# Gated linear attention and pooling mixer with top-4 mixture-of-experts layer

A Trainium2 kernel in raw Bass, and a series of changes to it. Each change is traced through the code, then its result is given.

The kernel runs three phases: `mixer` handles sixteen prompt tiles and one sample tile and routes tokens to experts, `experts` works through the routed rows in chunks of 320, and `final` normalises the result. Each phase gives each engine that it uses its own program, and inside a phase hand-written semaphores order the engines. `Event` wraps a semaphore that rises `per` times a trip, so `wait(eng, t, k)` asks for t * per + k. In `experts`, the tensor engine multiplies weights split into high and low parts, the vector and scalar engines form the gated activation and the rows in `osb`, and the pool engine gathers token rows and adds the finished rows of the previous chunk to `y`.

## The inputs

The reference program's inputs, by name, type and shape:

~~~text
x_prompt: float32 [1, 2048, 1024]
x_sample: float32 [8, 8, 1024]
state_gla: float32 [1, 8, 4, 64, 128]
state_pool: float32 [1, 8, 15, 512]
norm1: float32 [1, 1024]
w_in: float32 [1, 1024, 2064]
w_gk2: float32 [1, 16, 256]
b_gk: float32 [1, 256]
gla_norm: float32 [1, 128]
w_pool: float32 [1, 4, 128, 128]
pool_scale: float32 [1, 512]
w_o: float32 [1, 1024, 1024]
norm2: float32 [1, 1024]
w_router: float32 [1, 1024, 32]
b_router: float32 [1, 32]
w_gate_up: float32 [1, 32, 1024, 2048]
b_gate_up: float32 [1, 32, 2048]
w_down: float32 [1, 32, 1024, 1024]
b_down: float32 [1, 32, 1024]
final_norm: float32 [1024]
~~~

## The kernel

This version passes the check below. Parts that the changes do not touch are left out, as marked.

~~~python
from contextlib import ExitStack
import numpy as np
import concourse.bass as bass
from concourse import mybir
F32 = mybir.dt.float32
F32R = mybir.dt.float32r
I32 = mybir.dt.int32
U32 = mybir.dt.uint32
ALU = mybir.AluOpType
ACT = mybir.ActivationFunctionType
AX = mybir.AxisListType.X
P = 128
D = 1024
KD = D // P
SEQ = 2048
NSEQ, LSEQ = 8, 8
NS = NSEQ * LSEQ
PT = SEQ // P
NT = PT + 1
TOK = SEQ + NS
H, DK, DV = 4, 64, 128
QK = H * DK
VW = H * DV
RANK = 16
GATE_DIV = 16.0
C = 64
NC = P // C
PW = 512
NG = 4
BUF = 15
O_Q, O_K, O_V, O_OG, O_GLR, O_U = 0, QK, 2 * QK, 2 * QK + VW, 2 * QK + 2 * VW, 2 * QK + 2 * VW + RANK
IN_COLS = O_U + PW
NE = 32
TOPK = 4
FF = D
EPS = 1e-5
LIMIT = 7.0
ALPHA = 1.702
CHUNK = 320
SUBS = [(0, 128), (128, 128), (256, 64)]
CPE = -(-TOK // CHUNK)
REGION = CPE * CHUNK
SLOTS = NE * REGION
MAXC = TOK * TOPK // CHUNK + NE
NTAB = 64
ROWS = TOK + CHUNK
PIECE = 4096
assert MAXC + 1 <= NTAB
def constants():
# ... lines 50 to 54 left out
    c["scan_p"] = np.tile((np.arange(P) % C != 0).astype(np.float32), (P, 2))
    c["scan_s"] = np.tile((np.arange(NS) % LSEQ != 0).astype(np.float32), (P, 2))
    c["causal_p"] = np.tile((np.arange(C)[None, :] >= (p % C)[:, None]).astype(np.int32), (1, H))
    j, i = np.arange(NS)[:, None], np.arange(NS)[None, :]
    c["causal_s"] = np.tile(((i >= j) & (i // LSEQ == j // LSEQ)).astype(np.int32), (1, H))
    c["seq_of"] = (np.arange(NS)[:, None] // LSEQ == np.arange(NSEQ)[None, :]).astype(np.float32)
    c["expert_no"] = np.tile(np.arange(NE, dtype=np.float32), (P, TOPK))
# ... lines 62 to 64 left out
    c["inv_first"] = np.tile(first.astype(np.float32).reshape(1, -1), (P, 1))
    c["inv_rest"] = np.tile(np.repeat(1.0 / w, BUF).astype(np.float32)[None, :], (P, 1))
# ... lines 67 to 71 left out
class Event:
    def __init__(self, ctx, nc, name, per=1):
        self.sem = ctx.enter_context(nc.semaphore(name))
        self.per = per
    def done(self, ins):
        ins.then_inc(self.sem, 1)
    def wait(self, eng, t, k=None):
        if isinstance(t, int) and t < 0:
            return
        eng.wait_ge(self.sem, t * self.per + (self.per if k is None else k))
class Tile:
    def __init__(self, pair, par, kind="p"):
        self.t = pair * 2 + par
        self.pair, self.par, self.kind = pair, par, kind
        self.n = P if kind == "p" else NS
        self.static = isinstance(self.t, int)
def mixer(nc, I, O, X, tab, ctab, eps_rows):
    with ExitStack() as ctx:
        def sb(name, shape, dt=F32):
            return ctx.enter_context(nc.sbuf_tensor(name, shape, dt))
        def sem(name):
            return ctx.enter_context(nc.semaphore(name))
        def ev(name, per=1):
            return Event(ctx, nc, name, per)
        bank = [ctx.enter_context(nc.psum_tensor(f"bank{b}", [P, 512], F32)) for b in range(8)]
# ... lines 97 to 173 left out
        os_new = vs[1][0:NS, :]
        w_sem, wo_sem, c_sem = sem("w_loaded"), sem("wo_loaded"), sem("consts_loaded")
        init_sem = sem("dram_init")
        x_in = [sem("x_in0"), sem("x_in1")]
        y_st, h_st = [sem("y_stored0")], [sem("h_stored0")]
        slot_st = [sem("slots_scattered0"), sem("slots_scattered1")]
        old_st = sem("states_stored")
        s0_in = sem("sampled_states_loaded")
        no_sem = sem("chunk_numbers_loaded")
        memo = ev("cleared")
        E = {n: ev(n, per) for n, per in dict(
# ... lines 185 to 187 left out
            AT=1, kdT=1, ATs=2, kdTz=2, Sp=2, Pc=2, Pt=4, Sm=2, S=2, zp=1, zpe=1, o=1, os=1, osq=1,
# ... lines 189 to 191 left out
        s_misc = ev("sample_steps")
        s_misc2 = ev("sample_inputs_kept")
        s_S8, s_P8, s_T8 = ev("s_S8"), ev("s_P8"), ev("s_T8")
        s_tab = ev("table_steps")
        s_cnt = ev("counted")
        s_old, s_olde, s_newt, s_newe, s_pnt, s_pne = (ev(n) for n in (
            "old_rows_turned", "old_rows_kept", "new_rows_turned", "new_rows_kept",
            "prompt_rows_turned", "prompt_rows_kept"))
        N_W, N_C = 8, 16
        block = ctx.enter_context(nc.Block())
        xp, xs = I["x_prompt"][0], I["x_sample"].rearrange("b l d -> (b l) d")
        def rows_of(ap, T):
            return ap[SEQ:TOK, :] if T.kind == "s" else ap[bass.ds(T.t * P, P), :]
        def wv(E_, eng, T, k=None, back=0):
            E[E_].wait(eng, T.t - back, k)
        def waitx(eng, T):
            eng.wait_ge(x_in[T.par], T.pair * 16 + 16)
        @block.sync
        def _(sp):
            def c_load(dst, src):
                sp.dma_start(dst, src).then_inc(c_sem, 16)
            def load_x(T):
                if T.t > 1:
                    sp.wait_ge(y_st[0], 16 * (T.t - 1))
                wv("h", sp, T, back=2)
                src = xs if T.kind == "s" else xp[bass.ds(T.t * P, P), :]
                sp.dma_start(x[T.par][0:T.n, :], src).then_inc(x_in[T.par], 16)
            def store(T):
                wv("x1", sp, T)
                sp.dma_start(rows_of(X["y"], T), x[T.par][0:T.n, :]).then_inc(y_st[0], 16)
                wv("h", sp, T)
                sp.dma_start(rows_of(X["h"], T), h[0:T.n, :]).then_inc(h_st[0], 16)
            load_x(Tile(0, 0))
            c_load(n1[:, :], I["norm1"].partition_broadcast(P))
# ... lines 226 to 255 left out
            for t in range(2):
                store(Tile(0, t))
                load_x(Tile(1, t))
            with sp.Fori(1, PT // 2 - 1) as i:
                for t in range(2):
                    store(Tile(i, t))
                    sp.wait_ge(y_st[0], 16 * (i * 2 + t + 1))
                    wv("h", sp, Tile(i, t))
                    sp.dma_start(x[t][:, :], xp[bass.ds((i * 2 + t + 2) * P, P), :]).then_inc(x_in[t], 16)
            store(Tile(PT // 2 - 1, 0))
            load_x(Tile(PT // 2, 0, "s"))
            store(Tile(PT // 2 - 1, 1))
            E["S"].wait(sp, PT - 1)
            for c in range(2):
                sp.dma_start(O["gla_p"][0, 0].rearrange("(a c) k v -> c k a v", c=2)[c],
                             S[c * DK:(c + 1) * DK, :, :]).then_inc(old_st, 16)
            s_pne.wait(sp, 0)
            sp.dma_start(O["pool_p"][0, 0], last_rows).then_inc(old_st, 16)
            E["og"].wait(sp, PT)
            sg_in = I["state_gla"][0].rearrange("b (a c) k v -> c k b a v", c=2)
            for c in range(2):
                for a in range(2):
                    sp.dma_start(S0[c * DK:(c + 1) * DK, :, a, :], sg_in[c, :, :, a, :]).then_inc(s0_in, 16)
            sp.dma_start(chunk_no, I["chunk_no"]).then_inc(no_sem, 16)
            store(Tile(PT // 2, 0, "s"))
            s_newe.wait(sp, 0)
            for b in range(NSEQ):
                sp.dma_start(O["pool_s"][0, b, BUF - LSEQ:BUF, :],
                             os_new[b * LSEQ:(b + 1) * LSEQ, :]).then_inc(old_st, 16)
            s_S8.wait(sp, 0, NSEQ)
            sg_out = O["gla_s"][0].rearrange("b (a c) k v -> c k b a v", c=2)
            for c in range(2):
                for a in range(2):
                    sp.dma_start(sg_out[c, :, :, a, :], S0[c * DK:(c + 1) * DK, :, a, :]).then_inc(old_st, 16)
            sp.wait_ge(old_st, 16 * (1 + 2 + 1 + NSEQ + 4))
            sp.wait_ge(y_st[0], 16 * NT)
            sp.wait_ge(h_st[0], 16 * NT)
            sp.wait_ge(init_sem, 48)
            sp.wait_ge(slot_st[0], 64 * ((NT + 1) // 2))
            sp.wait_ge(slot_st[1], 64 * (NT // 2))
        @block.tensor
        def _(pe):
            B = bank
            def turn(src, b, ks, n, e):
                for q, k in enumerate(ks):
                    ins = pe.transpose(B[b][:, q * n:(q + 1) * n], src[0:n, k * P:(k + 1) * P], ident[0:n, 0:n])
                E[e].done(ins)
            def proj_T(b, cols, n, e, m=P):
                for q, c0 in enumerate(cols):
                    for k in range(KD):
                        ins = pe.matmul(B[b][0:m, q * n:(q + 1) * n], w_in[:, k, c0:c0 + m], xT[:, k, 0:n],
                                        start=(k == 0), stop=(k == KD - 1))
                E[e].done(ins)
            def proj(b, c0, n, e):
                for k in range(KD):
                    ins = pe.matmul(B[b][0:n, :], xT[:, k, 0:n], w_in[:, k, c0:c0 + 512],
                                    start=(k == 0), stop=(k == KD - 1))
                E[e].done(ins)
            def f_turn(T):
                wv("xn", pe, T)
                wv("vse", pe, T, back=1)
                turn(xn, 0, range(4), T.n, "trA")
                wv("sg", pe, T, back=1)
                turn(xn, 1, range(4, 8), T.n, "trB")
            def f_glr(T):
                wv("xTe", pe, T)
                wv("zz", pe, T, back=1)
                proj_T(7, [O_GLR], T.n, "glr", RANK)
            def f_qk(T):
                wv("qks", pe, T, back=1)
                proj_T(2, [O_Q, O_Q + P, O_K, O_K + P], T.n, "qk")
            def f_z(T):
                wv("glrs", pe, T)
                for a in range(2):
                    ins = pe.matmul(B[7][:, a * T.n:(a + 1) * T.n], w_gk[:, a * P:(a + 1) * P],
                                    glrs[:, 0:T.n], start=True, stop=True)
                E["z"].done(ins)
            def f_u(T):
                wv("uxe", pe, T, back=1)
                proj_T(3, [O_U + g * P for g in range(NG)], T.n, "u")
            def f_v(T):
                proj(0, O_V, T.n, "v")
            def f_og(T):
                proj(1, O_OG, T.n, "og")
# ... lines 340 to 362 left out
            def m_inter(T, c):
                for a in range(H):
                    ins = pe.matmul(B[5][c * C:(c + 1) * C, a * DV:(a + 1) * DV],
                                    qdz[T.par][:, a, c * C:(c + 1) * C], Sp[c][:, a // 2, :],
                                    start=False, stop=(a == H - 1), skip_group_check=True)
                if c == NC - 1:
                    E["o"].done(ins)
            def m_P(T, c):
                wv("kdTz", pe, T)
                if c == 0:
                    wv("ohr", pe, T, back=1)
                else:
                    wv("Pt", pe, T, 2)
                for a in range(2):
# ... lines 377 to 379 left out
            def m_pool(T):
                wv("dT", pe, T)
                wv("kdTz", pe, T)
                for g in range(NG):
                    ins = pe.matmul(B[4][:, g * T.n:(g + 1) * T.n], w_pool[:, g, :], dT[T.par][:, g, 0:T.n],
                                    start=True, stop=True)
                E["zp"].done(ins)
# ... lines 387 to 404 left out
            def b_hT(T):
                wv("h", pe, T)
                turn(h, 6, range(4), T.n, "hA")
                turn(h, 4, range(4, 8), T.n, "hB")
            def b_router(T):
                wv("hTe", pe, T)
                for k in range(KD):
                    ins = pe.matmul(B[5][0:T.n, 0:NE], hT[:, k, 0:T.n], w_r[:, k, :],
                                    start=(k == 0), stop=(k == KD - 1))
                E["lgp"].done(ins)
            def b_rank(T):
                wv("sel", pe, T)
                pe.matmul(B[6][0:T.n, 0:NE], before[0:T.n, 0:T.n], sel[0:T.n, :], start=True, stop=False)
                wv("selsum", pe, T, back=1)
                ins = pe.matmul(B[6][0:T.n, 0:NE], ones[:, 0:T.n], selsum[:, :], start=False, stop=True)
                E["rank"].done(ins)
# ... lines 421 to 428 left out
            def back(T):
# ... lines 430 to 440 left out
                b_rank(T)
            pe.wait_ge(c_sem, 16 * N_CONST)
            pe.wait_ge(w_sem, 16 * 4)
            pe.wait_ge(wo_sem, 16 * 3)
            memo.wait(pe, 0, 7)
            for t in range(2):
                front(Tile(0, t))
                back(Tile(0, t))
            with pe.Fori(1, PT // 2) as i:
                for t in range(2):
                    front(Tile(i, t))
                    back(Tile(i, t))
            E["hTe"].wait(pe, PT - 1)
            for g in range(NG):
                ins = pe.transpose(B[4][0:BUF, g * P:(g + 1) * P], ux[1][:, g, P:P + BUF], ident[:, :])
            s_pnt.done(ins)
            T = Tile(PT // 2, 0, "s")
# ... lines 458 to 462 left out
            front(T)
            E["uxe"].wait(pe, PT)
            s_olde.wait(pe, 0)
            for g in range(NG):
# ... lines 467 to 511 left out
            b_rank(T)
            E["selsum"].wait(pe, PT)
            E["ohr"].wait(pe, PT)
            s_cnt.done(pe.matmul(B[6][:, 0:NE], ones[:, :], selsum[:, :], start=True, stop=True))
        @block.scalar
        def _(act):
            B = bank
            def f_ss(T):
                waitx(act, T)
                wv("trB", act, T, back=1)
                E["ss1"].done(act.activation(xn[0:T.n, :], x[T.par][0:T.n, :], ACT.Square,
                                             accum_out=ss1[0:T.n, :]))
            def f_xT(T):
                for half, e in enumerate(("trA", "trB")):
# ... lines 526 to 528 left out
                    E["xTe"].done(act.activation(
                        xT[:, 4 * half:4 * half + 4, 0:T.n],
                        B[half][:, 0:4 * T.n].rearrange("p (k n) -> p k n", k=4), ACT.Copy))
            def f_glr(T):
                wv("glr", act, T)
                E["glrs"].done(act.activation(glrs[:, 0:T.n], B[7][0:RANK, 0:T.n], ACT.Copy))
            def f_qk(T):
                wv("qk", act, T)
                wv("kd", act, T, back=1)
                E["qks"].done(act.activation(qks[:, :, 0:T.n], B[2][:, 0:4 * T.n].rearrange(
                    "p (k n) -> p k n", k=4), ACT.Copy))
            def f_gate(T):
                wv("az", act, T)
                E["e1"].done(act.activation(e1[:, 0:2 * T.n], az[:, 0:2 * T.n], ACT.Exp, scale=-1.0))
                wv("e1", act, T)
                E["l1"].done(act.activation(l1[:, 0:2 * T.n], e1[:, 0:2 * T.n], ACT.Ln, bias=1.0))
            def f_u(T):
                wv("u", act, T)
                src = B[3][:, 0:4 * T.n]
                if T.kind == "p":
                    wv("dT", act, T, back=2)
                    wv("hist", act, T, back=1)
                    E["uxe"].done(act.activation(ux[T.par][:, :, BUF:], src.rearrange("p (g n) -> p g n", g=NG),
                                                 ACT.Copy))
                else:
                    s_misc2.done(act.activation(uxs[:, :, :, BUF:], src.rearrange(
                        "p (g s l) -> p g s l", g=NG, l=LSEQ), ACT.Copy))
                    E["uxe"].done(act.activation(uc[:, :, :], src.rearrange("p (g n) -> p g n", g=NG), ACT.Copy))
            def f_v(T):
                wv("v", act, T)
                wv("Pc", act, T, back=2)
                E["vse"].done(act.activation(vs[T.par][0:T.n, :], B[0][0:T.n, :], ACT.Copy))
            def f_og(T):
                wv("og", act, T)
                E["eog"].done(act.activation(eog[0:T.n, :], B[1][0:T.n, :], ACT.Exp, scale=-1.0))
            def f_decay(T):
                wv("Dm", act, T)
                wv("qdz", act, T, back=1)
                E["eqk"].done(act.activation(eq[:, 0:2 * T.n], Dm[:, 0:2 * T.n], ACT.Exp, scale=1 / GATE_DIV))
                wv("kd", act, T, back=1)
                E["eqk"].done(act.activation(ek[:, 0:2 * T.n], Dm[:, 0:2 * T.n], ACT.Exp, scale=-1 / GATE_DIV))
            def f_small(T):
                wv("Pt", act, T, back=2)
                Gc = G[:, :].rearrange("p (q c) -> p q c", c=C)
                E["esm"].done(act.activation(esm[T.par][:, 0, :], Gc[:, :, C // 2 - 1], ACT.Exp, scale=1 / GATE_DIV))
                E["esm"].done(act.activation(esm[T.par][:, 1, :], Gc[:, :, C - 1], ACT.Exp, scale=1 / GATE_DIV))
                wv("lr", act, T)
                E["esm"].done(act.activation(esm[T.par][:, 2, :], lr[:, :], ACT.Exp, scale=1 / GATE_DIV))
            def m_os(T):
                wv("o", act, T)
                wv("on", act, T, back=1)
                E["os"].done(act.activation(os_[0:T.n, :], B[5][0:T.n, :], ACT.Copy))
            def m_pool(T):
                wv("zp", act, T)
                wv("mix", act, T, back=1)
                E["zpe"].done(act.activation(cat[:, NG:, 0:T.n], B[4][:, 0:4 * T.n].rearrange(
                    "p (g n) -> p g n", g=NG), ACT.Copy))
            def m_oT(T):
                wv("oT", act, T)
                E["oTe"].done(act.activation(cat[:, 0:H, 0:T.n], B[6][:, 0:4 * T.n].rearrange(
                    "p (g n) -> p g n", g=H), ACT.Copy, scale=glan[:, 0:1]))
            def b_ss(T):
                wv("x1", act, T)
                wv("hB", act, T, back=1)
                if not (T.static and T.t == 0):
                    act.wait_ge(h_st[0], T.t * 16)
                E["ss2"].done(act.activation(h[0:T.n, :], x[T.par][0:T.n, :], ACT.Square, accum_out=ss2[0:T.n, :]))
            def b_hT(T):
                for half, e in enumerate(("hA", "hB")):
                    wv(e, act, T)
                    b = (6, 4)[half]
                    E["hTe"].done(act.activation(hT[:, 4 * half:4 * half + 4, 0:T.n],
                                                 B[b][:, 0:4 * T.n].rearrange("p (k n) -> p k n", k=4), ACT.Copy))
            def b_gates(T):
                wv("ng", act, T)
                E["e4"].done(act.activation(e4[0:T.n, :], top[0:T.n, 0:TOPK], ACT.Exp, bias=ng[0:T.n, 0:1],
                                            accum_out=sum4[0:T.n, :]))
            def front(T):
                f_ss(T)
                f_xT(T)
                f_glr(T)
# ... lines 610 to 616 left out
            def back(T):
                m_pool(T)
                m_os(T)
                m_oT(T)
                b_ss(T)
                b_hT(T)
                b_gates(T)
            act.wait_ge(c_sem, 16 * N_CONST)
            for t in range(2):
                front(Tile(0, t))
                back(Tile(0, t))
            with act.Fori(1, PT // 2) as i:
                for t in range(2):
                    front(Tile(i, t))
                    back(Tile(i, t))
            s_pnt.wait(act, 0)
            E["on1"].wait(act, PT - 1)
            s_pne.done(act.activation(last_rows.rearrange("r (g c) -> r g c", g=NG), B[4][0:BUF, :].rearrange("r (g c) -> r g c", g=NG),
                                      ACT.Copy))
            s_old.wait(act, 0)
            s_olde.done(act.activation(uxs[:, :, :, 0:BUF], B[4][:, 0:480].rearrange(
                "p (g s r) -> p g s r", g=NG, s=NSEQ), ACT.Copy))
            T = Tile(PT // 2, 0, "s")
            f_ss(T)
# ... lines 641 to 652 left out
            s_newt.wait(act, 0)
            s_newe.done(act.activation(os_new, B[4][0:NS, :], ACT.Copy))
            m_os(T)
            m_pool(T)
# ... lines 657 to 661 left out
        def _(dve):
            B = bank
            def tt(e, out, a, b, op):
                E[e].done(dve.tensor_tensor(out, a, b, op))
# ... lines 666 to 673 left out
            def f_gate(T):
# ... lines 675 to 685 left out
                wv("gk", dve, T)
                mask = scan_p if T.kind == "p" else scan_s
                wv("esm", dve, T, back=1)
                E["G"].done(dve.tensor_tensor_scan(G[:, 0:n2_], mask[:, 0:n2_], gk[:, 0:n2_], 0.0,
# ... lines 690 to 697 left out
            def f_og(T):
                wv("eog", dve, T)
                E["dog"].done(dve.tensor_scalar(dog[0:T.n, :], eog[0:T.n, :], 1.0, None, ALU.add))
                wv("dog", dve, T)
                E["rog"].done(dve.reciprocal(dog[0:T.n, :], dog[0:T.n, :]))
                wv("rog", dve, T)
                tt("sg", sg[T.par][0:T.n, :], B[1][0:T.n, :], dog[0:T.n, :], ALU.mult)
# ... lines 705 to 728 left out
            def small(T, k, c, s=slice(0, P)):
                return esm[T.par][s, k, c::NC].unsqueeze(2).to_broadcast([s.stop - s.start, 2, DV])
            def m_Sp(T, c):
                if c == 0:
                    wv("esm", dve, T)
                    wv("S", dve, T, back=1)
                else:
                    wv("S", dve, T, 1)
                tt("Sp", Sp[c][:, :, :], S[:, :, :], small(T, 0, c), ALU.mult)
# ... lines 738 to 763 left out
            def b_x1(T):
                for half in range(2):
                    c = slice(half * 512, (half + 1) * 512)
                    wv("mix", dve, T, half + 1)
                    tt("x1", x[T.par][0:T.n, c], B[4 + half][0:T.n, :], x[T.par][0:T.n, c], ALU.add)
            def b_h(T):
                wv("ss2", dve, T)
                E["ms2"].done(dve.tensor_scalar(ms2[0:T.n, :], ss2[0:T.n, :], 1.0 / D, EPS, ALU.mult, ALU.add))
                wv("rs2", dve, T)
                wv("x1", dve, T)
                E["h"].done(dve.scalar_tensor_tensor(h[0:T.n, :], x[T.par][0:T.n, :], rs2[0:T.n, 0:1], n2[0:T.n, :],
                                                     ALU.mult, ALU.mult))
# ... lines 776 to 818 left out
            def front(T):
                f_ms(T)
                f_gate(T)
                f_qd(T)
                f_og(T)
            def back(T):
# ... lines 825 to 834 left out
                b_slot(T)
            dve.wait_ge(c_sem, 16 * N_CONST)
            for buf in (S, selsum, ATs, kdTz, qdz[0], qdz[1]):
                memo.done(dve.memset(buf[tuple([slice(None)] * len(buf.shape))], 0.0))
# ... lines 839 to 849 left out
            T = Tile(PT // 2, 0, "s")
# ... lines 851 to 887 left out
            def chain(ins):
                step[0] += 1
                s_tab.done(ins)
                s_tab.wait(dve, 0, step[0])
# ... lines 892 to 899 left out
            def bc(a):
                return a[0:1, :].unsqueeze(1).to_broadcast([1, NTAB, NE])
# ... lines 902 to 915 left out
        def _(pool):
            def root(T, src, dst, e_in, e, m):
                wv(e_in, pool, T)
                E[e].done(pool.tensor_tensor(dst[0:T.n, :], src[0:T.n, :], neghalf[0:T.n, 0:m], ALU.pow))
            one = ones[:, 0:NG * BUF].rearrange("p (g r) -> p g r", g=NG)
            def f_pool(T):
# ... lines 922 to 939 left out
                W = BUF + L
                A = pa[:, :, 0:s * W].rearrange("p g (s w) -> p g s w", s=s)
                B_ = pb[:, :, 0:s * W].rearrange("p g (s w) -> p g s w", s=s)
                def grow(dst, a, g0, lo, step, k):
                    E["pool"].done(pool.tensor_tensor(dst[:, g0:, :, lo:W], a[:, g0:, :, lo:W],
                                                      a[:, g0:, :, lo - step:W - step], ALU.add))
                    wv("pool", pool, T, k)
# ... lines 947 to 960 left out
            def b_routed(T, back=0):
                wv("slot", pool, T, back=back)
                wv("gate", pool, T, back=back)
                wv("tokid", pool, T, back=back)
            def b_scatter(par, n):
                for k in range(TOPK):
                    pool.indirect_dma_start(
                        X["slots"][:, :], bass.IndirectOffsetOnAxis(slot[par][0:n, k:k + 1], 0),
                        meta[par][0:n, k, :], None).then_inc(slot_st[par], 16)
# ... lines 970 to 979 left out
            neg.wait(pool, 0)
            pool.wait_ge(c_sem, 16 * N_CONST)
            pool.wait_ge(init_sem, 48)
            for t in range(2):
# ... lines 984 to 987 left out
            T = Tile(PT // 2, 0, "s")
# ... lines 989 to 991 left out
N_CONST = 2 + 11 + 2 + 3 + 1
def experts(nc, I, X, tab):
    with ExitStack() as ctx:
        def sb(name, shape, dt=F32):
            return ctx.enter_context(nc.sbuf_tensor(name, shape, dt))
        def sem(name):
            return ctx.enter_context(nc.semaphore(name))
        def ev(name, per=1):
            return Event(ctx, nc, name, per)
        B = [ctx.enter_context(nc.psum_tensor(f"ebank{b}", [P, 512], F32)) for b in range(7)]
# ... lines 1002 to 1018 left out
        mcur = sb("slots_now", [P, 3, 2], I32)
        raw_in = [sem("raw_in0"), sem("raw_in1")]
        ld, meta_in, x_in, bd_in, sc = (sem(n) for n in ("loaded", "slots_in", "rows_in", "b_down_in", "rows_added"))
        bturn, bkept = ev("bias_turned"), ev("bias_kept")
        hi, lo = ev("w_hi", 6), ev("w_lo", 6)
        trx, xhe, xle = ev("x_turned", 8), ev("x_hi", 8), ev("x_lo", 8)
        gu, dn = ev("gate_up_done", 8), ev("down_done", 6)
        mc, bc = ev("slots_now_set", 2), ev("bias_now_set")
        g1, u1, u1b, gm, ac = (ev(n, 8) for n in ("gate_clamped", "up_clamped", "up_plus1", "gate_times_up", "act_done"))
        sgm, ahe, ale = ev("sigmoid_done", 8), ev("act_hi", 8), ev("act_lo", 8)
        ob, osc = ev("out_biased", 6), ev("out_scaled", 6)
        mc0, last = ev("first_slots_set"), ev("last_rows_scaled")
        carry = sb("carry", [1, 1])
        wgu = I["w_gate_up"][0].rearrange("e (k p) n -> e p k n", p=P)
        wdn = I["w_down"][0].rearrange("e (k p) n -> e p k n", p=P)
        def n_chunks(eng):
            return eng.value_load(tab[0:1, 2 * NTAB:2 * NTAB + 1], min_val=1, max_val=MAXC)
        def expert_of(eng, i):
            return eng.value_load(tab[0:1, bass.ds(i, 1)], min_val=0, max_val=NE - 1)
        block = ctx.enter_context(nc.Block())
        @block.sync
        def _(sp):
            def piece(e, i, p):
                sp.wait_ge(lo.sem, i * 6 + (p + 1))
                s = p % 2
                if p < 4:
                    v = raw[s][:, :].rearrange("p (g k c) -> p g k c", g=2, k=KD)
                    for g in range(2):
                        sp.dma_start(v[:, g], wgu[e, :, :, g * FF + p * 256:g * FF + (p + 1) * 256]).then_inc(raw_in[s], 16)
                else:
                    v = raw[s][:, :].rearrange("p (k c) -> p k c", k=KD)
                    for q in range(2):
# ... lines 1051 to 1054 left out
            with sp.Fori(0, n) as i:
                e = expert_of(sp, i)
                for p in range(6):
                    piece(e, i, p)
                    if p == 2:
                        ob.wait(sp, i, 3)
                        sp.dma_start(bd[:, :], I["b_down"][0, bass.ds(e, 1), :].to_broadcast([P, D])).then_inc(bd_in, 16)
            e = expert_of(sp, n)
# ... lines 1063 to 1065 left out
        def _(pe):
            def turn_x(i, k):
                for s0, m in SUBS:
                    ins = pe.transpose(B[k % 4][:, s0:s0 + m], xg[0:m, s0 // P, k * P:(k + 1) * P], ident[0:m, 0:m])
                trx.done(ins)
            def gate_up(i, j):
                p, jj = j // 2, j % 2
                if jj == 0:
                    pe.wait_ge(lo.sem, i * 6 + (p + 3))
                if j >= 2:
                    u1.wait(pe, i, j - 1)
# ... lines 1077 to 1085 left out
            def down(i, half, s):
                s0, m = SUBS[s]
                if s == 0:
                    pe.wait_ge(lo.sem, i * 6 + (4 + half + 3))
                pe.wait_ge(ob.sem, i * 6 + (3 * half + s + 1))
                h_, l_ = (w[half][:, :].rearrange("p (k c) -> p k c", k=KD) for w in (wh, wl))
                out = B[4 + s][0:m, :]
                for k in range(KD):
                    pe.matmul(out, ah[:, k, s0:s0 + m], h_[:, k, :], start=(k == 0), stop=False)
                    pe.matmul(out, ah[:, k, s0:s0 + m], l_[:, k, :], start=False, stop=False)
                    ins = pe.matmul(out, al[:, k, s0:s0 + m], h_[:, k, :], start=False, stop=(k == KD - 1))
                dn.done(ins)
            pe.wait_ge(ld, 32)
            for q in range(2):
# ... lines 1100 to 1110 left out
            with pe.Fori(0, n) as i:
                xle.wait(pe, i)
                for j in range(8):
                    gate_up(i, j)
                ale.wait(pe, i)
                for s in range(3):
                    down(i, 0, s)
# ... lines 1118 to 1125 left out
                down(i, 1, 1)
                down(i, 1, 2)
        @block.scalar
        def _(act):
            def w_hi(i, p):
                if p >= 2:
                    if p - 2 < 4:
                        gu.wait(act, i, 2 * (p - 2) + 2)
                act.wait_ge(raw_in[p % 2], i * 96 + 32 * (p // 2 + 1))
                hi.done(act.activation(wh[p % 2][:, :], raw[p % 2][:, :], ACT.Copy))
            def x_hi(i, k):
                trx.wait(act, i, k + 1)
                xhe.done(act.activation(xh[:, k, :], B[k % 4][:, 0:CHUNK], ACT.Copy))
            def swiglu(i, j):
                g1.wait(act, i, j + 1)
                if j == 0:
                    ob.wait(act, i, 3)
                else:
                    ac.wait(act, i, j)
                sgm.done(act.activation(sg_[:, :], g_[:, :], ACT.Sigmoid, scale=ALPHA))
                ac.wait(act, i, j + 1)
                ahe.done(act.activation(ah[:, j, :], a_[j % 2][:, :], ACT.Copy))
            def scale(i, half, s):
                s0, m = SUBS[s]
                ob.wait(act, i, 3 * half + s + 4)
                v = osb[0:m, s, half * 512:(half + 1) * 512]
                osc.done(act.activation(v, v, ACT.Copy, scale=mcur[0:m, s, 1:2].bitcast(F32)))
            w_hi(0, 0)
            w_hi(0, 1)
            for k in range(KD):
                x_hi(0, k)
            mc0.wait(act, 0, 4)
            osc.done(act.activation(carry[:, :], carry[:, :], ACT.Copy))
            osc.wait(act, 0, 1)
            n = n_chunks(act)
            with act.Fori(0, n) as i:
                for p in range(4):
                    swiglu(i, 2 * p)
                    swiglu(i, 2 * p + 1)
                    w_hi(i, p + 2)
                for s in range(3):
                    scale(i, 0, s)
                dn.wait(act, i, 3)
                w_hi(i + 1, 0)
                for k in range(4):
                    x_hi(i + 1, k)
                scale(i, 1, 0)
                for k in range(4, 8):
                    x_hi(i + 1, k)
                scale(i, 1, 1)
                scale(i, 1, 2)
                dn.wait(act, i, 6)
                w_hi(i + 1, 1)
        @block.vector
        def _(dve):
            def w_lo(i, p):
                hi.wait(dve, i, p + 1)
                lo.done(dve.tensor_tensor(wl[p % 2][:, :], raw[p % 2][:, :], wh[p % 2][:, :].bitcast(F32), ALU.subtract))
            def x_lo(i, k):
                xhe.wait(dve, i, k + 1)
                xle.done(dve.tensor_tensor(xl[:, k, :], B[k % 4][:, 0:CHUNK], xh[:, k, :].bitcast(F32), ALU.subtract))
            def clamp(i, j):
                G, U = B[2 * (j % 2)][:, 0:CHUNK], B[2 * (j % 2) + 1][:, 0:CHUNK]
                gu.wait(dve, i, j + 1)
                g1.done(dve.tensor_scalar(g_[:, :], G, bcur[:, j:j + 1], LIMIT, ALU.add, ALU.min))
                u1.done(dve.tensor_scalar(u_[:, :], U, bcur[:, KD + j:KD + j + 1], LIMIT, ALU.add, ALU.min))
                u1.wait(dve, i, j + 1)
                u1b.done(dve.tensor_scalar(u2[:, :], u_[:, :], -LIMIT, 1.0, ALU.max, ALU.add))
                g1.wait(dve, i, j + 1)
                u1b.wait(dve, i, j + 1)
                gm.done(dve.tensor_tensor(gu_[:, :], g_[:, :], u2[:, :], ALU.mult))
                gm.wait(dve, i, j + 1)
                sgm.wait(dve, i, j + 1)
                if j >= 2:
                    ale.wait(dve, i, j - 1)
                ac.done(dve.tensor_tensor(a_[j % 2][:, :], gu_[:, :], sg_[:, :], ALU.mult))
            def out_bias(i, half, s):
                s0, m = SUBS[s]
                c = slice(half * 512, (half + 1) * 512)
                dn.wait(dve, i, 3 * half + s + 1)
                if half == 0 and s == 0:
                    dve.wait_ge(bd_in, i * 16 + 16)
                    dve.wait_ge(sc, i * 48 + 48)
                ob.done(dve.tensor_tensor(osb[0:m, s, c], B[4 + s][0:m, :], bd[0:m, c], ALU.add))
            def take_slots(i):
                dve.wait_ge(meta_in, i * 48 + 48)
                dve.wait_ge(x_in, i * 48 + 48)
                dve.wait_ge(sc, i * 48 + 48)
                mc.done(dve.tensor_copy(mcur[:, 0:2, :], mnx[:, 0:2, :]))
                mc.done(dve.tensor_copy(mcur[0:64, 2, :], mnx[0:64, 2, :]))
            for q in range(2):
                lo.done(dve.memset(u2[:, q:q + 1], 0.0))
            for q in range(2, 5):
                ob.done(dve.memset(u2[:, q:q + 1], 0.0))
            lo.wait(dve, 0, 2)
            for q in range(2):
                bturn.wait(dve, 0, q + 1)
                bkept.done(dve.tensor_copy(bgu[:, 8 * q:8 * q + 8, :],
                                           B[4 + q][:, 0:8 * NE].rearrange("p (j e) -> p j e", j=8)))
            bkept.wait(dve, 0, 2)
            ob.wait(dve, 0, 3)
            w_lo(0, 0)
            w_lo(0, 1)
            for k in range(KD):
                x_lo(0, k)
            dve.wait_ge(meta_in, 48)
            mc0.done(dve.memset(osb[:, :, :], 0.0))
            mc0.done(dve.memset(carry[:, :], 0.0))
            mc0.done(dve.tensor_copy(mcur[:, 0:2, :], mnx[:, 0:2, :]))
            mc0.done(dve.tensor_copy(mcur[0:64, 2, :], mnx[0:64, 2, :]))
            mc0.wait(dve, 0, 4)
            n = n_chunks(dve)
            with dve.Fori(0, n) as i:
# ... lines 1239 to 1259 left out
        def _(pool):
            def load_slots(i):
                r = pool.value_load(tab[0:1, bass.ds(i + NTAB, 1)], min_val=0, max_val=SLOTS - CHUNK)
                for s, (s0, m) in enumerate(SUBS):
                    pool.dma_start(mnx[0:m, s, :], X["slots"][bass.ds(r + s0, m), :]).then_inc(meta_in, 16)
            def gather():
                for s, (s0, m) in enumerate(SUBS):
                    pool.indirect_dma_start(
                        xg[0:m, s, :], None, X["h"][:, :],
                        bass.IndirectOffsetOnAxis(mnx[0:m, s, 0:1].bitcast(U32), 0)).then_inc(x_in, 16)
            def act_lo(i, j):
                ahe.wait(pool, i, j + 1)
                ale.done(pool.tensor_tensor(al[:, j, :], a_[j % 2][:, :], ah[:, j, :].bitcast(F32), ALU.subtract))
            def add_rows():
                for s, (s0, m) in enumerate(SUBS):
                    pool.indirect_dma_start(
                        X["y"][:, :], bass.IndirectOffsetOnAxis(mcur[0:m, s, 0:1].bitcast(U32), 0),
                        osb[0:m, s, :], None, compute_op=ALU.add).then_inc(sc, 16)
            load_slots(0)
            pool.wait_ge(meta_in, 48)
            gather()
            mc0.wait(pool, 0, 4)
            n = n_chunks(pool)
            with pool.Fori(0, n) as i:
                osc.wait(pool, i, 1)
                act_lo(i, 0)
                add_rows()
                act_lo(i, 1)
                act_lo(i, 2)
                act_lo(i, 3)
                mc.wait(pool, i)
                act_lo(i, 4)
                load_slots(i + 1)
                act_lo(i, 5)
                pool.wait_ge(meta_in, i * 48 + 96)
                trx.wait(pool, i)
                act_lo(i, 6)
                gather()
                act_lo(i, 7)
            osc.wait(pool, n, 1)
            mc.wait(pool, n - 1)
            last.done(pool.tensor_tensor(carry[:, :], carry[:, :], carry[:, :], ALU.add))
            add_rows()
            pool.wait_ge(sc, n * 48 + 48)
            pool.wait_ge(x_in, n * 48 + 48)
def final(nc, I, O, X):
    with ExitStack() as ctx:
        def sb(name, shape, dt=F32):
            return ctx.enter_context(nc.sbuf_tensor(name, shape, dt))
        def ev(name, per=1):
            return Event(ctx, nc, name, per)
        nf = sb("final_rows", [P, D])
        neghalf = sb("fneghalf", [P, 1])
        y = [sb(f"y{b}", [P, D]) for b in range(2)]
        yo = [sb(f"yo{b}", [P, D]) for b in range(2)]
        junk = sb("fjunk", [P, D])
        ss, ms, rs = ([sb(f"f{n}{b}", [P, 1]) for b in range(2)] for n in ("ss", "ms", "rs"))
        y_in = [ctx.enter_context(nc.semaphore(f"y_in{b}")) for b in range(2)]
        out_st = [ctx.enter_context(nc.semaphore(f"out_stored{b}")) for b in range(2)]
        nf_in = ctx.enter_context(nc.semaphore("final_norm_in"))
# ... lines 1320 to 1322 left out
        ST = Tile(PT // 2, 0, "s")
        def every(eng, f):
            for t in range(2):
                f(Tile(0, t))
            with eng.Fori(1, PT // 2) as i:
                for t in range(2):
                    f(Tile(i, t))
            f(ST)
        @block.sync
        def _(sp):
            sp.dma_start(nf[:, :], I["final_norm"].partition_broadcast(P)).then_inc(nf_in, 16)
            def load(T):
                eo.wait(sp, T.t - 2)
                src = X["y"][SEQ:TOK, :] if T.kind == "s" else X["y"][bass.ds(T.t * P, P), :]
                sp.dma_start(y[T.par][0:T.n, :], src).then_inc(y_in[T.par], 16)
            every(sp, load)
        @block.scalar
        def _(act):
            def square(T):
# ... lines 1342 to 1345 left out
                eo.wait(act, T.t - 1)
                if not (T.static and T.t == 0):
                    store(T.t - 1, 1 - T.par, P)
            def store(t, par, n):
                if n == P:
                    dst = O["y_p"][0][bass.ds(t * P, P), :]
                else:
                    dst = O["y_s"].rearrange("b l d -> (b l) d")
                act.dma_start(dst, yo[par][0:n, :]).then_inc(out_st[par], 16)
            every(act, square)
            eo.wait(act, PT)
            store(PT, 0, NS)
            act.wait_ge(out_st[0], 16 * (PT // 2 + 1))
            act.wait_ge(out_st[1], 16 * (PT // 2))
        @block.gpsimd
        def _(pool):
            neg.done(pool.memset(neghalf[:, :], -0.5))
            neg.wait(pool, 0)
            def root(T):
                ems.wait(pool, T.t)
                eo.wait(pool, T.t - 2)
                ers.done(pool.tensor_tensor(rs[T.par][0:T.n, :], ms[T.par][0:T.n, :], neghalf[0:T.n, :], ALU.pow))
            every(pool, root)
        @block.vector
        def _(dve):
            dve.wait_ge(nf_in, 16)
            def norm(T):
# ... lines 1373 to 1376 left out
                dve.wait_ge(y_in[T.par], T.pair * 16 + 16)
                if not (T.static and T.pair == 0):
                    dve.wait_ge(out_st[T.par], T.pair * 16)
                eo.done(dve.scalar_tensor_tensor(yo[T.par][0:T.n, :], y[T.par][0:T.n, :], rs[T.par][0:T.n, 0:1],
                                                 nf[0:T.n, :], ALU.mult, ALU.mult))
            every(dve, norm)
def build(nc, I, O):
    X = {
        "slots": nc.dram_tensor("slot_rows", [SLOTS, 2], I32).ap(),
        "h": nc.dram_tensor("h_rows", [ROWS, D], F32).ap(),
        "y": nc.dram_tensor("y_rows", [ROWS, D], F32).ap(),
    }
    with nc.sbuf_tensor("chunk_table", [1, 2 * NTAB + 1], I32) as tab:
        with ExitStack() as ctx:
            ctab = {n: ctx.enter_context(nc.sbuf_tensor("t_" + n, [1, *s], F32)) for n, s in dict(
# ... lines 1392 to 1395 left out
_INS = ["x_prompt", "x_sample", "state_gla", "state_pool", "norm1", "w_in", "w_gk2", "b_gk", "gla_norm", "w_pool",
        "pool_scale", "w_o", "norm2", "w_router", "b_router", "w_gate_up", "b_gate_up", "w_down", "b_down",
        "final_norm"]
_OUTS = {"y_p": (1, SEQ, D), "y_s": (NSEQ, LSEQ, D), "gla_p": (1, 1, H, DK, DV), "pool_p": (1, 1, BUF, PW),
         "gla_s": (1, NSEQ, H, DK, DV), "pool_s": (1, NSEQ, BUF, PW)}
def kernel(**inputs):
# ... lines 1402 to 1406 left out
    I = {n[3:]: nc.dram_tensor(n, a.shape, mybir.dt.from_np(a.dtype), kind="ExternalInput").ap()
         for n, a in arrays.items()}
    O = {n: nc.dram_tensor(f"out_{n}", s, F32, kind="ExternalOutput").ap() for n, s in _OUTS.items()}
# ... lines 1410 to 1413 left out
~~~

## The check

Each version is built for the chip and then run in the instruction-level simulator with its race detector on. The run must end, and the outputs must be finite and agree with the reference within bounds. A version can fail by a data race (a PSUM bank conflict among them), a semaphore race, a deadlock, NaN or inf, wrong values, a read of memory that it has not written, or a refusal by the build. The simulator fills memory that was never written with NaN and refuses most reads of bytes that still belong to an earlier tile.

## Change 1, to the kernel above

~~~diff
--- before.py
+++ after.py
@@ -1281,7 +1281,7 @@
             mc0.wait(pool, 0, 4)
             n = n_chunks(pool)
             with pool.Fori(0, n) as i:
-                osc.wait(pool, i, 1)
+                osc.wait(pool, i, 0)
                 act_lo(i, 0)
                 add_rows()
                 act_lo(i, 1)
~~~

The change lowers the count of `osc` that the pool loop awaits at the top of each iteration from 6i + 1 to 6i. Two things are to be checked: whether all six `scale` writes of the previous iteration to `osb` are ordered before `add_rows` reads it, and whether the first iteration's `add_rows` finds `osb` and `mcur` already set.

`osc` rises once for the `carry` copy and six times a trip for `scale`, so 6i is met by the copy and 6i - 1 scales. The count alone leaves out `scale(i - 1, 1, 2)`. The next pool call, `act_lo(i, 0)`, waits with `ahe.wait(pool, i, j + 1)` for 8i + 1. That increment sits on the last copy of `swiglu(i, 0)`, which the scalar engine issues after that scale, a `w_hi` and the sigmoid. The Trainium skill's page on PSUM states that ScalarE's queue is a strict FIFO and that an increment attached to an engine instruction fires on its completion. So `ahe` at 8i + 1 stands behind all six scales, and `add_rows` stands below that wait.

At i = 0 the wait asks for 0. The pool has already passed `mc0.wait(pool, 0, 4)`, whose four increments cover the zeroing of `osb` and both copies into `mcur`. The first `add_rows` therefore adds zeros, and `out_bias` overwrites `osb` only after `dve.wait_ge(sc, i * 48 + 48)`, three transfers of 16.

Verdict: it passes the check.

Result: the version passed the check.

## Change 2, on top of change 1

~~~diff
--- before.py
+++ after.py
@@ -590,8 +590,7 @@
             def b_ss(T):
                 wv("x1", act, T)
                 wv("hB", act, T, back=1)
-                if not (T.static and T.t == 0):
-                    act.wait_ge(h_st[0], T.t * 16)
+                act.wait_ge(h_st[0], T.t * 16)
                 E["ss2"].done(act.activation(h[0:T.n, :], x[T.par][0:T.n, :], ACT.Square, accum_out=ss2[0:T.n, :]))
             def b_hT(T):
                 for half, e in enumerate(("hA", "hB")):
@@ -1138,12 +1137,12 @@
                 xhe.done(act.activation(xh[:, k, :], B[k % 4][:, 0:CHUNK], ACT.Copy))
             def swiglu(i, j):
                 g1.wait(act, i, j + 1)
-                if j == 0:
-                    ob.wait(act, i, 3)
-                else:
-                    ac.wait(act, i, j)
+                if not (isinstance(i, int) and i == 0 and j == 0):
+                    act.wait_ge(ac.sem, i * 8 + j)
                 sgm.done(act.activation(sg_[:, :], g_[:, :], ACT.Sigmoid, scale=ALPHA))
                 ac.wait(act, i, j + 1)
+                if j == 0:
+                    act.wait_ge(dn.sem, i * 6)
                 ahe.done(act.activation(ah[:, j, :], a_[j % 2][:, :], ACT.Copy))
             def scale(i, half, s):
                 s0, m = SUBS[s]
@@ -1154,9 +1153,6 @@
             w_hi(0, 1)
             for k in range(KD):
                 x_hi(0, k)
-            mc0.wait(act, 0, 4)
-            osc.done(act.activation(carry[:, :], carry[:, :], ACT.Copy))
-            osc.wait(act, 0, 1)
             n = n_chunks(act)
             with act.Fori(0, n) as i:
                 for p in range(4):
@@ -1187,6 +1183,7 @@
             def clamp(i, j):
                 G, U = B[2 * (j % 2)][:, 0:CHUNK], B[2 * (j % 2) + 1][:, 0:CHUNK]
                 gu.wait(dve, i, j + 1)
+                dve.wait_ge(sgm.sem, i * 8 + j)
                 g1.done(dve.tensor_scalar(g_[:, :], G, bcur[:, j:j + 1], LIMIT, ALU.add, ALU.min))
                 u1.done(dve.tensor_scalar(u_[:, :], U, bcur[:, KD + j:KD + j + 1], LIMIT, ALU.add, ALU.min))
                 u1.wait(dve, i, j + 1)
@@ -1211,6 +1208,7 @@
                 dve.wait_ge(meta_in, i * 48 + 48)
                 dve.wait_ge(x_in, i * 48 + 48)
                 dve.wait_ge(sc, i * 48 + 48)
+                dve.wait_ge(osc.sem, i * 6)
                 mc.done(dve.tensor_copy(mcur[:, 0:2, :], mnx[:, 0:2, :]))
                 mc.done(dve.tensor_copy(mcur[0:64, 2, :], mnx[0:64, 2, :]))
             for q in range(2):
@@ -1296,7 +1294,7 @@
                 act_lo(i, 6)
                 gather()
                 act_lo(i, 7)
-            osc.wait(pool, n, 1)
+            osc.wait(pool, n, 0)
             mc.wait(pool, n - 1)
             last.done(pool.tensor_tensor(carry[:, :], carry[:, :], carry[:, :], ALU.add))
             add_rows()
~~~

The change drops the `carry` copy that raised `osc`, lowers the last `osc` wait, and changes or adds waits in `b_ss`, `swiglu`, `clamp` and `take_slots`. Two things are to be checked: whether `swiglu` rewrites `ah` only after `down` of the previous iteration has read it, and whether `osc` at 6i and 6n covers every `scale` write that `add_rows` reads from `osb`.

`down` reads `ah` and raises `dn` on its last matmul, six times a trip. `act.wait_ge(dn.sem, i * 6)` stands before the copy into `ah` at j = 0, and the copies for j = 1 to 7 are issued later on that queue. The Trainium skill's TensorE page states that matmuls complete in program order, so 6i covers every earlier read. The scalar engine already passed this value at `dn.wait(act, i, 6)` one trip before, so nothing new can block.

With the `carry` copy gone, `osc` is raised only by the six `scale` calls of a trip. 6i and 6n therefore mean every scale of all earlier trips, three subtiles by two halves. At i = 0 the pool has `mc0` at 4, so `osb` is zeroed and `mcur` set. The first `scale` still follows these writes, behind the fourth increment of `ob`.

The other waits close no circle. `swiglu` asks at j = 0 for `ac` at 8i, which `swiglu(i - 1, 7)` awaited. `clamp` asks for `sgm` at 8i + j, which the preceding call awaited. `take_slots` asks for `osc` at 6i, which the pool awaited before the `add_rows` behind `dve.wait_ge(sc, i * 48 + 48)`. `b_ss` asks for 0 at tile 0.

Verdict: it passes the check.

Result: the version passed the check.

## Change 3, on top of change 2

~~~diff
--- before.py
+++ after.py
@@ -1195,6 +1195,8 @@
                 sgm.wait(dve, i, j + 1)
                 if j >= 2:
                     ale.wait(dve, i, j - 1)
+                else:
+                    dve.wait_ge(ale.sem, i * 8 + 0)
                 ac.done(dve.tensor_tensor(a_[j % 2][:, :], gu_[:, :], sg_[:, :], ALU.mult))
             def out_bias(i, half, s):
                 s0, m = SUBS[s]
~~~

The change makes `clamp`, for the first two `j` of an iteration, await `ale` at 8i before it writes `a_`. Two things are to be checked: whether the pool can finish `act_lo(i - 1, 7)` without any vector step that follows this wait, and whether both halves of `a_` are overwritten only after their readers in the previous iteration have finished.

Before the new wait, `clamp(i, 0)` passes `sgm.wait(dve, i, j + 1)`, that is 8i + 1, raised by `swiglu(i, 0)`. On the scalar engine that call follows `dn.wait(act, i, 6)` of trip i - 1, which is `dn` at 6i. The last `down` of that trip, `down(i, 1, 2)` in the loop, stands below `ale.wait(pe, i)`, which for trip i - 1 asks for 8(i - 1) + 8 = 8i. So `ale` has reached 8i before the vector engine comes to the new line, and no vector step behind it is needed. At i = 0 the line asks for 0.

`a_[j % 2]` has two halves. In trip i - 1 their last readers are j = 6 and j = 7: the copy into `ah` on the scalar engine and `act_lo` on the pool. `ale` rises only in `act_lo`, eight times a trip, so 8i means all eight have completed. Each of them stood behind `ahe.wait(pool, i, j + 1)`, so the copies have completed too. For j from 2 on, `ale.wait(dve, i, j - 1)` covers `act_lo(i, j - 2)`, the previous user of the same half.

Verdict: it passes the check.

Result: the version passed the check.

## Change 4, on top of change 1

~~~diff
--- before.py
+++ after.py
@@ -1296,7 +1296,7 @@
                 act_lo(i, 6)
                 gather()
                 act_lo(i, 7)
-            osc.wait(pool, n, 1)
+            osc.wait(pool, n, 0)
             mc.wait(pool, n - 1)
             last.done(pool.tensor_tensor(carry[:, :], carry[:, :], carry[:, :], ALU.add))
             add_rows()
~~~

The change lowers the count of `osc` that the pool awaits after its loop from 6n + 1 to 6n. Two things are to be checked: whether `mcur` is settled by `mc.wait(pool, n - 1)` before the final `add_rows` uses it, and whether the last `scale` write to `osb` is ordered before that `add_rows`, given the increment from the `carry` copy.

`mc.wait(pool, n - 1)` asks for 2(n - 1) + 2 = 2n, both copies of every `take_slots`. The pool already passed that value inside its last trip at `mc.wait(pool, i)`. `mcur` is settled for the final `add_rows`.

In the version it starts from, `osc` rises once for the `carry` copy and six times a trip, 6n + 1 in all. A wait for 6n is met by the copy and 6n - 1 scales, so it ends at `scale(n - 1, 1, 1)`. After the loop there is no further `act_lo` whose wait on `ahe` would cover the missing one; only `mc.wait(pool, n - 1)` and the `carry` addition stand before `add_rows`.

The third transfer of `add_rows` reads `osb[0:m, s, :]` with s = 2, all 1024 columns. `out_bias(n - 1, 1, 2)` writes columns 512 to 1023 of those 64 rows behind `dn` alone; its engine last awaited `sc` at 48n, which excludes the final `add_rows`. Write and read are unordered. `scale(n - 1, 1, 2)` rewrites the same columns just as unordered, but it waits for that `out_bias`, so the vector write is met first.

Verdict: it fails with a data race.

Result: the version failed with a data race.

~~~text
RaceCondition: Single-core race (core 0)
WRITE(osb) without proper synchronization with prior op READ(osb) that updates rows_added to 1584, but this WRITE only waited on rows_added >= 1536. The prior op is SDMA packets on SWDGE queue 0 (qPoolDynamic) engines 0,1,2,3,4,5,6,7,8,9,10,11,12,13,14,15 (#364 on engine 0).
Prior Instruction I-4061 :  PL DMACopy out=[dt.float32@y_rows_set:[[1024, 2432], [1, 1024]]] in=[dt.float32@osb_set+2048:[[3072, 64], [1, 1024]], dt.uint32@slots_now_set+4:[[6, 64], [1, 1]], R[Pool_last_index_4059]] queue=qPoolDynamic mode=Copy oob_is_err=True cce_op=AluOpType.add single_packet=False ant_dge_precooked=False  update:S[rows_added]+=16
[cut]
~~~
